# A change to a kernel

A Trainium2 kernel in Tile. Each change is traced through the code before it is run; then its result is given, and at the end why.

## The inputs

From the reference program:

~~~python
D_MODEL = 1024
BATCH = 1
SEQ = 512
DEPTH = 2
N_MIXERS = 3
GLA_HEADS = 4
GLA_DK = D_MODEL // 2 // GLA_HEADS
GLA_DV = D_MODEL // GLA_HEADS
GLA_RANK = 16
GLA_NORMALIZER = 16.0
GLA_CHUNK = 64
GLA_IN = 2 * GLA_HEADS * GLA_DK + 2 * GLA_HEADS * GLA_DV + GLA_RANK
GDN_HEADS = 8
GDN_DK = D_MODEL // GDN_HEADS
GDN_DV = D_MODEL // GDN_HEADS
GDN_CONV = 4
GDN_CHUNK = 64
GDN_CONV_CH = 2 * GDN_HEADS * GDN_DK + GDN_HEADS * GDN_DV
GDN_IN = GDN_CONV_CH + GDN_HEADS * GDN_DV + 2 * GDN_HEADS
SG_WIDTH = D_MODEL
SG_GROUPS = 8
SG_CHUNK = 128
D_FF = ((8 * D_MODEL // 3 + 127) // 128) * 128
FFN_CONV = 3
LN_EPS = 1e-5
RMS_EPS = 1e-6
ALPHA = (2 * DEPTH) ** 0.25
BETA = (8 * DEPTH) ** -0.25
N_GLA_LAYERS = len(range(0, DEPTH, N_MIXERS))
N_GDN_LAYERS = len(range(1, DEPTH, N_MIXERS))
N_SGU_LAYERS = len(range(2, DEPTH, N_MIXERS))
kernel_name = "hybrid_gla_gdn_sgu_convffn_deepnorm"
~~~

The reference program's inputs, by name, type and shape:

~~~text
x: float32 [1, 512, 1024]
gla_w_in: float32 [1, 1024, 3088]
gla_w_gk2: float32 [1, 16, 512]
gla_b_gk: float32 [1, 512]
gla_norm_w: float32 [1, 256]
gla_w_out: float32 [1, 1024, 1024]
gdn_w_in: float32 [1, 1024, 4112]
gdn_conv_w: float32 [1, 4, 3072]
gdn_a_log: float32 [1, 8]
gdn_dt_bias: float32 [1, 8]
gdn_norm_w: float32 [1, 128]
gdn_w_out: float32 [1, 1024, 1024]
sg_w_in: float32 [0, 1024, 2048]
sg_ln_g: float32 [0, 1024]
sg_ln_b: float32 [0, 1024]
sg_w_sp: float32 [0, 8, 128, 128]
sg_b_sp: float32 [0, 8, 128]
sg_w_out: float32 [0, 1024, 1024]
ffn_w_in: float32 [2, 1024, 5632]
ffn_conv_w: float32 [2, 3, 5632]
ffn_w_out: float32 [2, 2816, 1024]
ln_g: float32 [2, 2, 1024]
ln_b: float32 [2, 2, 1024]
~~~

## The kernel

This version passes the check below. Parts that the changes do not touch are left out, as marked.

~~~python
from contextlib import ExitStack
import concourse.bass as bass
import concourse.tile as tile
from concourse import mybir
from concourse.masks import make_identity
from concourse._compat import with_exitstack
F32 = mybir.dt.float32
F32R = mybir.dt.float32r
I32 = mybir.dt.int32
U8 = mybir.dt.uint8
AF = mybir.ActivationFunctionType
ALU = mybir.AluOpType
P = 128
D = 1024
S = 512
NTB = S // P
NC = D // P
DFF = 2816
NF = DFF // P
GH = 4
DH = 8
H0 = 32
ALPHA = 4.0 ** 0.25
FORMS = ("a11", "a22", "a12", "w1", "v2", "v3", "v4")
FOLD_ALL = {"b11": ("a11", 0), "t1": ("w1", 2), "t2": ("v2", 0), "b21": ("a12", 1), "t3": ("v3", 0), "b22": ("v4", 2),
            "t4": ("a22", 0)}
FOLD_NEW = {"b11": "b11", "t1": "b12", "t2": "b22", "b21": "b21", "t3": None, "b22": None, "t4": "b21"}
FOLD = [(n, FOLD_NEW[n], *FOLD_ALL[n]) for n in ("b11", "b21", "t1", "t2", "b22", "t3", "t4")]
LN_EPS = 1e-5
RMS_EPS = 1e-6
GLA_SCALE = 128.0 ** -0.5
GDN_SCALE = 128.0 ** -0.5
GROUPS = ((0, 8), (8, 16), (16, 22))
SLOTS = 45
FFN_SLOTS = 6
FOLDED = 6
AHEAD = 2
RAWB = 3
WB = 4
LOOKAHEAD = 2
TAIL = 4
HEADSTART = 4
INV_DELAY = 31.0
INV_APART = 3.2
CONV_DELAY = 6.0
COLS_DELAY = 64.0
SCORES_APART = 4.0
FIRST_CONVS = 2.0
BASE_PACE = 1.8
RESID_DELAY = 24.0
def c4(t):
    return t.rearrange("p (c i) -> p c i", c=4)
def blk(i, n=P):
    return slice(i * n, i * n + n)
class Trunk:
    def __init__(self, ctx, tc):
        self.tc = tc
        self.nc = nc = tc.nc
        self.n = 0
        ec = ctx.enter_context
        ap = ec(tc.tile_pool(name="acts", bufs=1))
        self.xh = ap.tile([P, NC, S], F32R, name="xh", tag="xh")
        self.xl = ap.tile([P, NC, S], F32R, name="xl", tag="xl")
        self.wp = ec(tc.tile_pool(name="wts", bufs=WB))
        self.hp = ec(tc.tile_pool(name="resid", bufs=2 * NTB))
        self.rp = ec(tc.tile_pool(name="raws", bufs=RAWB))
        self.cp = ec(tc.tile_pool(name="const", bufs=1))
        self.sp = ec(tc.tile_pool(name="small", bufs=4))
        self.pp = ec(tc.tile_pool(name="ps", bufs=8, space=bass.MemoryType.PSUM))
        self.dp = ec(tc.tile_pool(name="scratch", bufs=1, space=bass.MemoryType.DRAM))
        self.mp = None
        self.stage("gla", SLOTS)
        self.resets()
        self.ident = self.keep([P, P], "ident")
        make_identity(nc, self.ident)
        ones = self.keep([P, 32], "one")
        self.one, self.warm, self.eps = (ones[:, i:i + 1] for i in range(3))
        nc.gpsimd.memset(ones, 1.0)
        nc.gpsimd.memset(self.eps, LN_EPS)
        self.h = None
        self.plan = []
        self.issued = 0
        self.loaded = 0
        self.taken = 0
        self.held = 0
        self.look = 1
        self.pin = True
        self.ready = []
        self.dve = 0.0
        self.clk = 0.0
        self.tasks = []
        self.flags = {}
        self.tabled = None
        self.wide = None
        self.block = None
        self.next_block = 0.0
        self.late = []
        self.parts = []
        self.after = ()
        self.first = None
        self.between = None
    def uid(self, s):
        self.n += 1
        return f"{s}_{self.n}"
    def stage(self, name, slots):
        if self.mp is not None:
            self.mp.release()
        self.mp = self.tc.alloc_tile_pool(name=name, bufs=slots, reuse_waits="tile")
    def resets(self):
        self.reset = self.own([P, S], "reset")
        self.nc.vector.memset(self.reset, 1.0)
        self.nc.vector.memset(c4(self.reset)[:, :, 0:1], 0.0)
    def resid(self, s):
        return self.hp.tile([P, S], F32, name=self.uid(s), tag="h")
    def slot(self, s, dt=F32):
        return self.mp.tile([P, S], dt, name=self.uid(s), tag="slot")
    def room(self, s):
        return self.parts.pop(0) if self.parts else self.slot(s, F32R)
    def psum(self, s):
        return self.pp.tile([P, S], F32, name=self.uid(s), tag="bank")
    def small(self, shape, s, dt=F32, bufs=None):
        return self.sp.tile(shape, dt, name=self.uid(s), tag=s, bufs=bufs)
    def own(self, shape, s, dt=F32):
        return self.mp.tile(shape, dt, name=self.uid(s), tag=s, bufs=1)
    def keep(self, shape, s, dt=F32):
        return self.cp.tile(shape, dt, name=self.uid(s), tag=s)
    def spawn(self, gen, delay=0.0):
        self.tasks.append([self.clk + delay, gen])
    def set(self, name, delay=0.0):
        self.flags[name] = self.clk + delay
    def is_set(self, name):
        return name in self.flags and self.flags[name] <= self.clk
    def until(self, name):
        while not self.is_set(name):
            yield 0.4
    def pump(self):
        for t in list(self.tasks):
            if t[0] <= self.clk:
                try:
                    t[0] = self.clk + next(t[1])
                except StopIteration:
                    self.tasks.remove(t)
    def idle(self):
        self.clk = max(self.clk + 0.1, min(t[0] for t in self.tasks))
        self.pump()
    def wait(self, *names):
        while not all(self.is_set(x) for x in names):
            if not self.tasks:
                self.clk += 0.5
            else:
                self.idle()
    def drain(self):
        while self.tasks:
            self.idle()
    def mm(self, out, a, b, start=True, stop=True, joined=False):
        n = 1
        for d in b.shape[1:]:
            n *= d
        self.clk += n * (0.00045 if b.dtype == F32R else 0.00175)
        t = self.nc.tensor.matmul(out, a, b, start=start, stop=stop, skip_group_check=joined)
        if self.pin:
            self.tc.keep_in_program_order(t)
        if n == S:
            self.wide = t
        elif self.block is not None:
            self.behind(t, self.block)
            self.block = None
        return t
    def vec(self, cost, ready=0.0):
        self.dve = max(self.dve, self.clk + 0.2, ready) + cost
        return self.dve
    def tr(self, out, a, n=P):
        self.clk += 0.11
        t = self.nc.tensor.transpose(out, a, self.ident[:n, :n])
        if self.pin:
            self.tc.keep_in_program_order(t)
    def tr4(self, out, a):
        for j in range(4):
            self.tr(out[:, blk(j)], a[:, blk(j)])
    def mm4(self, out, a, b):
        for j in range(4):
            self.mm(out[:, blk(j)], a[:, blk(j)], b[:, blk(j)])
    def block_turn(self, apart):
        while self.clk < self.next_block:
            yield self.next_block - self.clk
        self.next_block = self.clk + apart
        self.block = self.wide
    def plan_fm(self, w, col):
        self.plan.append(("fm", w, col))
    def plan_tm(self, w, row, n, col, slots=False):
        self.plan.append(("tm", w, row, n, col, slots))
    def plan_rep(self, w, col):
        self.plan.append(("rep", w, col))
    def plan_pad(self, pieces):
        self.plan.append(("pad", pieces))
    def plan_out(self, w, row, n, tail=0):
        npair = (n + 1) // 2
        for hf in range(2):
            for cp in range(npair):
                self.plan_tm(w, row + 2 * cp * P, min(2, n - 2 * cp), hf * S, hf == 1 and cp >= npair - tail)
    def plan_fold(self, w, f0, f1):
        group = {"w": w, "f0": f0, "m": (f1 - f0) // 2}
        for name, quarter, _, _ in FOLD:
            for i in range(0, group["m"], 2):
                self.plan.append(("fold", group, name, quarter, i))
    @staticmethod
    def in_slots(item):
        return item[0] == "tm" and item[5]
    def issue(self, item):
# ... lines 210 to 216 left out
        raw = self.rp.tile([P, 1024], F32, name=self.uid("raw"), tag="raw")
        used = 1024
        if item[0] == "fm":
            _, w, col = item
            r3 = raw.rearrange("p (c f) -> p c f", c=NC)
            w3 = w[:, col:col + P].rearrange("(c p) f -> p c f", p=P)
            step = NC if self.issued else NC // 2
            for c in range(0, NC, step):
                (nc.sync if self.issued else nc.scalar).dma_start(r3[:, c:c + step, :], w3[:, c:c + step, :])
        else:
            _, w, row, n, col, _ = item
# ... lines 228 to 240 left out
        wh = self.wp.tile([P, 1024], F32R, name=self.uid("wh"), tag="wh")
        wl = self.wp.tile([P, 1024], F32R, name=self.uid("wl"), tag="wl")
# ... lines 243 to 254 left out
    def issue_rep(self, w, col):
        nc = self.nc
        raw = self.rp.tile([P, 1024], F32, name=self.uid("raw"), tag="raw")
        r3 = raw[:, :P].rearrange("p (c f) -> p c f", c=NC)
        nc.sync.dma_start(r3, w[:, col:col + 16].rearrange("(c p) f -> p c f", p=P))
        self.held += 1
        wt = self.wp.tile([P, 1024], F32R, name=self.uid("wh"), tag="wh").rearrange("p (c f) -> p c f", c=NC)
        w5 = wt[:, :, :96].rearrange("p c (r t f) -> p c r t f", r=3, t=2)
        src = r3.unsqueeze(2).to_broadcast([P, NC, 3, 16])
        self.opening(nc.scalar.copy(w5[:, :, :, 0, :], src),
                     nc.vector.tensor_sub(w5[:, :, :, 1, :], src, w5[:, :, :, 0, :]))
        return wt[:, :, :96]
    def issue_pad(self, pieces):
        nc = self.nc
        raw = self.rp.tile([P, 1024], F32, name=self.uid("raw"), tag="raw")
        r3 = raw[:, :S].rearrange("p (c f) -> p c f", c=NC)
        nc.gpsimd.memset(raw[:, :S], 0.0)
        for w, col, n, at in pieces:
            nc.sync.dma_start(r3[:, :, at:at + n], w[:, col:col + n].rearrange("(c p) f -> p c f", p=P))
        self.held += 1
        wt = self.wp.tile([P, 1024], F32R, name=self.uid("wh"), tag="wh").rearrange("p (c f) -> p c f", c=NC)
        self.split_out(wt[:, :, :64], wt[:, :, 64:], r3)
        self.vec(0.62)
        return wt
    def fold_load(self, group, quarter, i):
        w, m = group["w"], group["m"]
        n = min(2, m - i)
        if quarter == "b21":
            t = self.rp.tile([P, 1024], F32, name=self.uid("raw"), tag="raw")
        else:
            t = self.mp.tile([P, 1024], F32, name=self.uid(quarter), tag="folded", bufs=FOLDED)
        col = (int(quarter[2]) - 1) * S
        rows = w.rearrange("(c p) f -> p c f", p=P)
        c0 = group["f0"] + 2 * i + int(quarter[1]) - 1
        src = rows[:, c0:c0 + 2 * n - 1:2, col:col + S]
        self.nc.sync.dma_start(t[:, :n * S].rearrange("p (j f) -> p j f", j=n), src)
        group[quarter, i] = t
    def issue_fold(self, group, name, quarter, i):
        nc = self.nc
# ... lines 294 to 302 left out
        wh = self.wp.tile([P, 1024], F32R, name=self.uid("wh"), tag="wh")
        wl = self.wp.tile([P, 1024], F32R, name=self.uid("wl"), tag="wl")
# ... lines 305 to 307 left out
    def prefetch(self):
        while self.issued < min(len(self.plan), self.taken + self.look):
            self.load_ahead(self.issued + 1)
            item = self.plan[self.issued]
            if self.held == WB and not self.in_slots(item):
                break
            self.ready.append(self.issue(item))
            self.issued += 1
        self.load_ahead(self.taken + self.look + AHEAD)
    def load_ahead(self, until):
        self.loaded = max(self.loaded, self.issued)
        while self.loaded < min(len(self.plan), until) and self.plan[self.loaded][0] == "fold":
            _, group, _, quarter, i = self.plan[self.loaded]
            if quarter:
                self.fold_load(group, quarter, i)
            self.loaded += 1
    def weight(self):
        self.taken += 1
        self.prefetch()
        return self.ready.pop(0)
    def spend(self):
        self.held -= 1
        self.prefetch()
    def fm_mms(self, ps, w, lo, hi, late=False):
        o = ps[:, lo:hi]
        if not isinstance(w, list):
            m = w.shape[2]
            for c in range(NC):
                for i, x in enumerate((self.xh, self.xl)):
                    self.mm(ps[:m, lo:hi], w[:, c, :m], x[:, c, lo:hi], c + i == 0, c + i == NC)
                if c % 2:
                    self.pump()
            return
        if late:
# ... lines 342 to 344 left out
            else:
                order = (0, 0, xh), (0, 0, xl), (1, 0, xh), (1, 0, xl), (0, 1, xh), (1, 1, xh)
            for n, (i, part, x) in enumerate(order):
                for c in range(4):
                    self.mm(o, w[i][part][:, blk(c)], x[:, 4 * i + c, lo:hi], n + c == 0, n == 5 and c == 3)
                if n == 2 and self.between:
                    self.between()
# ... lines 352 to 355 left out
        for c in range(NC):
            xh, xl = self.xh[:, c, lo:hi], self.xl[:, c, lo:hi]
            wh, wl = (t[:, blk(c % 4)] for t in w[c // 4])
            self.mm(o, wh, xh, c == 0, False)
            self.mm(o, wh, xl, False, False)
            self.mm(o, wl, xh, False, c == NC - 1)
            if c % 2:
                self.pump()
    def fm_items(self, items):
        start = 0 if all(self.is_set(("x", tb)) for tb in range(NTB)) else HEADSTART
        first = items[:start]
        ws, banks = [], []
        for turn, half in enumerate((0, 1) if first else ()):
            self.wait(("x", 2 * half), ("x", 2 * half + 1))
            for i, f in enumerate(first):
                if not turn:
                    ws.append(self.weight())
                    banks.append(self.psum("fm"))
                self.fm_mms(banks[i], ws[i], half * 256, half * 256 + 256, self.pin and not turn and i < 2)
                if turn:
                    self.spend()
# ... lines 377 to 383 left out
    def tm_terms(self, ps, ah, al, wh, wl, first, last, joined=False):
        self.mm(ps, ah, wh, first, False, joined)
        self.mm(ps, ah, wl, False, False, joined)
        self.mm(ps, al, wh, False, last, joined)
    def tm_half(self, a, n, tail, done, slots=False, pieces=1):
        npair = (n + 1) // 2
        ps = [[self.psum("tm") for _ in range(pieces if tb == NTB - 1 else 1)] for tb in range(NTB)]
        def terms(tb, cp, w, piece=None):
            for i in range(len(ps[tb])) if piece is None else (piece,):
                cols = blk(i, S // len(ps[tb]))
                for j in range(min(2, n - 2 * cp)):
                    c = 2 * cp + j
                    self.tm_terms(ps[tb][i][:, cols], *a(c, tb), *(t[:, cols] for t in w[j]), c == 0, c == n - 1)
            self.pump()
# ... lines 398 to 414 left out
    def x_tm(self, done):
        a = lambda c, tb: (self.xh[:, c, blk(tb)], self.xl[:, c, blk(tb)])
        self.tm_half(a, NC, 1, done)
# ... lines 418 to 477 left out
    def exp_ln_table(self):
        load = self.nc.scalar.preload_act_table_set("natural_log_exp_and_others")
        self.tc.keep_in_program_order(load)
        self.table(load)
    def behind(self, ins, other):
        self.tc.add_manual_dep(
            ins.ins, other.ins.name,
            mybir.DependencyInfo(mybir.DependencyClass.NoSync, mybir.DependencyReason.DATA), reason="order")
    def table(self, ins):
        if self.tabled is not None:
            self.behind(ins, self.tabled)
        self.tabled = ins
    def split_out(self, dst_h, dst_l, src):
        return self.nc.scalar.copy(dst_h, src), self.nc.vector.tensor_sub(dst_l, src, dst_h)
    def opening(self, *parts):
        if self.first is not None:
            for ins, other in zip(parts, self.first):
                self.behind(ins, other)
        self.first = parts
    def rsqrt(self, y, x, n):
        nc = self.nc
        t = self.small([P, n], f"rs_t{n}", bufs=2)
        yi = y.bitcast(I32)
        nc.vector.tensor_single_scalar(yi, x.bitcast(I32), 1, op=ALU.logical_shift_right)
        nc.vector.tensor_scalar(yi, yi, -1.0, float(0x5F3759DF), op0=ALU.mult, op1=ALU.add)
        nc.vector.tensor_scalar_mul(x, x, -0.5)
        for _ in range(3):
            nc.vector.tensor_mul(t, y, x)
            nc.vector.tensor_mul(t, t, y)
            nc.vector.scalar_tensor_tensor(y, t, 1.5, y, ALU.add, ALU.mult)
    def columns(self, specs):
        loads = []
        for i, (rows, n, dst) in enumerate(specs):
            if i % 4 == 0:
                t = self.slot("rows")
# ... lines 513 to 516 left out
        ps, at = self.psum("cols"), 0
# ... lines 518 to 520 left out
        at = 0
        for _, n, dst in loads:
            self.nc.vector.tensor_copy(dst, ps[:, at:at + n])
            at += n
    def x_part(self, tb, hf):
        ps = self.psum("xT")
        self.tr4(ps, self.h[tb][hf])
        xs = (slice(None), slice(4 * hf, 4 * hf + 4), blk(tb))
        parts = self.split_out(self.xh[xs], self.xl[xs], c4(ps))
        if hf:
            self.set(("x", tb))
        return parts
    def load_x(self, x):
        nc = self.nc
        self.h = [[self.resid("h") for _ in range(2)] for _ in range(NTB)]
        def load(tb, hf):
            nc.sync.dma_start(self.h[tb][hf], x[blk(tb), blk(hf, S)])
            self.set(("h", tb, hf))
# ... lines 539 to 542 left out
        self.look = 0
        self.tc.keep_in_program_order(nc.scalar.copy(self.warm, self.one))
        ps = self.psum("warm")
        for _ in range(2):
# ... lines 547 to 559 left out
        def between():
            self.opening(*self.x_part(1, 1))
            self.look = 1
            self.prefetch()
            for tb in range(2, NTB):
                for hf in range(2):
                    load(tb, hf)
            self.look = LOOKAHEAD
        self.between = between
        def second():
            for tb in range(2, NTB):
                for hf in range(2):
                    self.last = self.x_part(tb, hf)
                yield 1.2
            for t, row in self.late:
                nc.gpsimd.tensor_copy(t[:, :1], self.xl[:, NC - 1, S - 1:].bitcast(F32))
                nc.gpsimd.dma_start(t, row.partition_broadcast(P))
        self.spawn(second(), 7.0)
    def ln_consts(self, g, b):
        self.lg, self.lb = self.keep([P, 4 * NC], "lg"), self.keep([P, 4 * NC], "lb")
        self.keep([P, 24], "pad")
        self.specs = [(w.rearrange("i j (c p) -> (i j c) p", p=P), 4 * NC, t)
                      for w, t in ((g, self.lg), (b, self.lb))]
    def ln_begin(self, li, g, b):
        self.li = li
        self.gb = None
        self.gb_rows = (g, b)
        for tb in range(NTB):
            self.flags.pop(("x", tb), None)
    def ln_gb(self, room=None):
        if self.gb is None:
            self.gb = []
            for src in self.gb_rows:
                for hf in range(2):
                    t = room.pop(0) if room else self.slot("gb")
                    self.nc.sync.dma_start(t, src[blk(hf, S)].partition_broadcast(P))
                    self.gb.append(t)
        return self.gb
    def sqrt_table(self):
        load = self.nc.scalar.preload_act_table_set("sqrt_and_others")
        self.tc.keep_in_program_order(load)
        self.table(load)
# ... lines 602 to 617 left out
    def ln(self, tb, spill=False):
# ... lines 619 to 629 left out
        for hf in range(2):
# ... lines 631 to 641 left out
            else:
                nc.scalar.copy(self.xh[xs], c4(xf))
            nc.vector.tensor_sub(self.xl[xs], c4(xf), self.xh[xs])
            ready = self.vec(0.7, self.clk + (2.6 if hf else 0.0))
# ... lines 646 to 664 left out
        def center(mv):
            for hf in range(2):
                nc.vector.scalar_tensor_tensor(h[hf], h[hf], mv[:, 0:1], gb[hf], ALU.subtract, ALU.mult)
# ... lines 668 to 688 left out
        def affine():
            for hf in range(2):
                for tb in range(NTB):
                    t = self.h[tb][hf]
                    nc.vector.tensor_mul(t, t, gb[hf])
                    nc.vector.tensor_add(t, t, gb[2 + hf])
                    self.set(("h", tb, hf))
                    yield 1.8
        self.spawn(affine(), 9.0)
    def ffn_plan(self, w_in, w_out):
        for f0, f1 in GROUPS:
            for f in range(f0, f1):
                self.plan_fm(w_in, f * P)
                self.plan_fm(w_in, DFF + f * P)
            if f1 < NF:
                self.plan_fold(w_out, f0, f1)
            else:
                for hf in range(2):
                    for f in range(f0, f1, 2):
                        self.plan_tm(w_out, f * P, min(2, f1 - f), hf * S, True)
    def ffn_consts(self, conv_w):
        cw = self.keep([P, 6 * NF], "ffn_cw" + str(len(self.specs)))
        rows = conv_w.rearrange("k (b p) -> (k b) p", p=P)
        n = 4 * NF
        self.specs += [(rows[:n], n, cw[:, :n]), (rows[n:], 2 * NF, cw[:, n:])]
        return cw
    def ffn_conv(self, ps, cw, b, a):
        nc = self.nc
        tap = lambda k: cw[:, k * 2 * NF + b:k * 2 * NF + b + 1]
        nc.scalar.activation(a, ps, AF.Identity, scale=tap(2))
        for d in (1, 2):
            nc.vector.scalar_tensor_tensor(a[:, d:], ps[:, :S - d], tap(2 - d), a[:, d:], ALU.mult, ALU.add)
        return a
    def ffn(self, cw, li, g, b, final, out=False):
        nc = self.nc
        self.stage(f"ffn{li}", FFN_SLOTS)
        fine = lambda: tuple(self.mp.tile([P, 1792], F32R, name=self.uid(n), tag=n, bufs=4) for n in ("fh", "fl"))
        for gi, (f0, f1) in enumerate(GROUPS):
            act, items, forms = {}, [], []
            last = gi == len(GROUPS) - 1
            if last:
                self.parts = [t[:, blk(i, S)] for _ in range(4) for t in fine() for i in range(3)]
                for _ in range(FOLDED):
                    t = self.mp.tile([P, 1024], F32, name=self.uid("b"), tag="folded", bufs=FOLDED)
                    self.parts += [t[:, blk(i, S)].bitcast(F32R) for i in range(2)]
            for f in range(f0, f1):
                def gate(ps, f=f):
                    a = self.ffn_conv(ps, cw, f, self.slot("conv"))
                    nc.scalar.activation(a, a, AF.Gelu)
                    act[f] = a
                def up(ps, f=f, f1=f1):
                    odd = (f - f0) % 2
                    if not odd:
                        t = self.mp.tile([P, 2048], F32, name=self.uid("form"), tag="form", bufs=2)
# ... lines 743 to 760 left out
                def plain(ps, f=f, f1=f1):
                    u = self.ffn_conv(ps, cw, NF + f, self.slot("conv"))
                    nc.vector.tensor_mul(u, u, act.pop(f))
                    t = self.room("gh"), self.room("gl")
                    self.split_out(*t, u)
                    forms.append(t)
                    if f == f1 - 3:
                        self.look = 5
                items += [gate, plain if last else up]
            self.fm_items(items)
            if last:
                self.drain()
                self.ln_begin(li, g, b)
                if out:
                    t = self.mp.tile([P, 2048], F32, name=self.uid("form"), tag="form", bufs=2)
# ... lines 776 to 781 left out
    def folded(self, forms, first):
# ... lines 783 to 787 left out
        def update(name, r, ps):
            low, high = (r, 0), (r, 1)
            top, right = (2 + r, 0), (2 + r, 1)
            at, op = {"b11": (top, ALU.add), "t1": (high, ALU.add), "t2": (right, ALU.subtract), "b21": (top, ALU.add),
                      "t3": (high, ALU.subtract), "b22": (right, ALU.add), "t4": (low, ALU.add)}[name]
            tb, hf = at
            h = self.h[tb][hf]
# ... lines 795 to 802 left out
        for name, _, form, at in FOLD:
# ... lines 804 to 820 left out
    def split_y(self, y, hf, sg):
        for tb in range(NTB):
            ps = self.psum("yT")
            self.tr4(ps, sg[tb][hf])
            y[tb][hf] = t = self.slot("yh", F32R), self.slot("yl", F32R)
            self.split_out(*t, ps)
            self.set(("y", tb, hf), 1.5)
    def gates(self, nw, width, sg):
        nc = self.nc
        r = S // width
        for hf in range(2):
            def done(tb, ps, hf=hf):
                t = self.slot("sg")
                nc.scalar.activation(t, ps, AF.Silu)
                t3 = t.rearrange("p (r d) -> p r d", r=r)
                nc.vector.tensor_mul(t3, t3, nw.unsqueeze(1).to_broadcast([P, r, width]))
                sg[tb][hf] = t
                self.set(("sg", tb, hf), 2.0)
            self.x_tm(done)
    def gla_plan(self, w_in, w_out):
        for hd in range(GH):
            self.plan_fm(w_in, hd * P)
            self.plan_fm(w_in, 512 + hd * P)
            if hd == 0:
                self.plan_rep(w_in, 3072)
        for base in (1024, 2048):
            for hf in range(2):
                for cp in range(NC // 2):
                    self.plan_tm(w_in, 2 * cp * P, 2, base + hf * S)
        self.plan_out(w_out, 0, NC, TAIL)
    def gla_consts(self, w_gk2, b_gk, norm_w):
        nc = self.nc
        self.gk2 = self.own([96, S], "gk2", F32R)
        def factor():
            raw = self.slot("gk")
            nc.gpsimd.tensor_copy(raw[:, :1], self.xl[:, NC - 1, 255:256].bitcast(F32))
            for i in range(6):
                nc.gpsimd.dma_start(raw[16 * i:16 * i + 16, :], w_gk2)
            yield 8.0
            yield from self.until(("x", NTB - 1))
            self.behind(nc.scalar.copy(self.gk2, raw[:96, :]), self.last[0])
            self.behind(nc.vector.tensor_sub(self.gk2[32:64, :], raw[32:64, :], self.gk2[32:64, :]), self.last[1])
        self.spawn(factor(), 3.0)
# ... lines 864 to 874 left out
    def gla(self, li, g, b):
# ... lines 876 to 880 left out
        for _ in range(GH):
# ... lines 882 to 884 left out
        def lr_done(ps):
            self.exp_ln_table()
            nc.scalar.copy(lr[:96, :], ps[:96, :])
            nc.vector.tensor_sub(lr[64:96, :], ps[64:96, :], lr[64:96, :])
            for hd in range(GH):
                self.spawn(prepare(hd), 4.0 + 6.0 * hd)
        def qk_done(ps, hd, which):
            t = self.slot("qk")
            if which == 0:
                nc.scalar.mul(t, ps, GLA_SCALE)
                q[hd] = t
            else:
                nc.scalar.copy(t, ps)
                k[hd] = t
                self.set(("qk", hd), 1.0)
        def prepare(hd):
            ps = self.psum("z")
            self.mm(ps, self.gk2[:, blk(hd)], lr[:96, :])
            z, na = self.slot("z"), self.slot("na")
            nc.scalar.activation(z, ps, AF.Identity, bias=self.b_gk[:, hd:hd + 1])
# ... lines 905 to 959 left out
        def turn(hd):
            pk = self.psum("kt")
            self.tr4(pk, prep[hd][3])
            kts[hd] = self.slot("kt")
            nc.scalar.copy(kts[hd], pk)
        def core(hd):
            yield from self.until(("prep", hd))
# ... lines 967 to 970 left out
            for ck in range(4):
                early, late = blk(2 * ck, 64), blk(2 * ck + 1, 64)
                self.mm(pa[:64, early], ke[:, early], qe[:, early])
                self.mm(pa[64:, late], ke[:, late], qe[:, late])
                self.mm(pa[:64, late], cx[:, early], cx[:, late])
            scr = sct[hd]
            for rows, cols in ((slice(0, 64), slice(0, P)), (slice(64, P), slice(64, P))):
# ... lines 978 to 985 left out
            yield 2.0
            vh, v0 = hd // 2, (hd % 2) * 256
            yield from self.until(("v", 3, vh))
            if hd > 0:
                yield from self.until(("outs", hd - 1))
            kt, kts[hd] = kts[hd], None
            vv = [v[ck][vh][:, v0:v0 + 256] for ck in range(4)]
            st, o[hd] = ([self.slot(s), self.slot(s)] for s in ("state", "o"))
            half = lambda t, ck: t[ck // 2][:, blk(ck % 2, 256)]
            pd = [self.psum("ds") for _ in range(2)]
            for ck in range(3):
                self.mm(half(pd, ck), kt[:, blk(ck)], vv[ck])
            for ck in range(3):
                if ck == 0:
                    nc.vector.tensor_copy(half(st, ck), half(pd, ck))
                else:
                    nc.vector.scalar_tensor_tensor(half(st, ck), half(st, ck - 1), dec[:, ck:ck + 1], half(pd, ck),
                                                   ALU.mult, ALU.add)
            yield 1.2
            self.set(("outs", hd))
            po = [self.psum("o") for _ in range(2)]
            for ck in range(4):
                self.mm(half(po, ck), scr[:, blk(ck)], vv[ck], True, ck == 0)
                if ck > 0:
                    self.mm(half(po, ck), qd[:, blk(ck)], half(st, ck - 1), False, True)
            for i in range(2):
                nc.scalar.copy(o[hd][i], po[i])
            for ck in range(4):
                nc.scalar.activation(half(po, ck), half(po, ck), AF.Square, accum_out=ss[:, hd, ck:ck + 1])
            yield 1.0
            prep[hd] = None
# ... lines 1017 to 1035 left out
        for hf in range(2):
            def v_done(tb, ps, hf=hf):
                v[tb][hf] = t = self.slot("v")
                nc.scalar.copy(t, ps)
                self.set(("v", tb, hf), 2.4)
            self.x_tm(v_done)
# ... lines 1042 to 1045 left out
    def mixer_out(self, y, li, g, b, final=None):
        self.ln_begin(li, g, b)
        def a(c, tb):
            hf = c // 4
            self.wait(("y", tb, hf))
            return tuple(t[:, blk(c % 4)] for t in y[tb][hf])
        self.out_proj(a, NC, True, self.ln)
    def gdn_plan(self, w_in, w_out):
        for hd in range(DH):
            if hd == HEADSTART:
                self.plan_pad([(w_in, 4096, 8, 0), (w_in, 4104, 8, H0)])
            self.plan_fm(w_in, 1024 + hd * P)
        for base in (2048, 0):
            for hd in range(DH):
                self.plan_fm(w_in, base + hd * P)
        for hf in range(2):
            for cp in range(NC // 2):
                self.plan_tm(w_in, 2 * cp * P, 2, 3072 + hf * S)
        self.plan_out(w_out, 0, NC, TAIL)
    def gdn_consts(self, conv_w, a_log, dt_bias, norm_w):
        nc = self.nc
        self.gdn_cw = self.keep([P, 96], "gdn_cw")
        self.specs.append((conv_w.rearrange("k (b p) -> (k b) p", p=P), 96, self.gdn_cw))
        self.gdn_nw = self.keep([P, P], "gdn_nw")
        self.late.append((self.gdn_nw, norm_w))
        self.gdn_al = self.keep([P, 2], "gdn_al")
        nc.gpsimd.dma_start(self.gdn_al[H0:H0 + 8, 0:1], a_log.unsqueeze(1))
        nc.gpsimd.dma_start(self.gdn_al[H0:H0 + 8, 1:2], dt_bias.unsqueeze(1))
    def gdn_conv(self, ps, b, a):
        nc = self.nc
        tap = lambda k: self.gdn_cw[:, k * 24 + b:k * 24 + b + 1]
        nc.scalar.activation(a, ps, AF.Identity, scale=tap(3))
        for d in (1, 2, 3):
            self.conv = nc.vector.scalar_tensor_tensor(a[:, d:], ps[:, :S - d], tap(3 - d), a[:, d:],
                                                       ALU.mult, ALU.add)
        self.table(nc.scalar.activation(a, a, AF.Silu))
        return a
    def gdn(self, li, g, b):
# ... lines 1084 to 1100 left out
        def ba_done(ps):
            self.exp_ln_table()
            z, na = self.slot("z"), self.slot("na")
            nc.scalar.copy(z[:64, :], ps[64:, :])
            nc.vector.tensor_add(z[:64, :], z[:64, :], ps[:64, :])
            self.table(nc.scalar.activation(ba[:8, :], z[:8, :], AF.Exp, scale=-1.0))
# ... lines 1107 to 1145 left out
        def squares(hd):
            for i in (hd, hd + 1):
                pt = self.psum("qT")
                self.tr4(pt, q[i])
                for ck in range(4):
                    nc.scalar.activation(pt[:, blk(ck)], pt[:, blk(ck)], AF.Square, accum_out=ssq[:, 0, i, ck:ck + 1])
                self.set(("ssq", 0, i))
        def k_done(ps, hd):
            k[hd] = self.gdn_conv(ps, 8 + hd, self.resid("conv"))
            if hd % 2:
                delay = CONV_DELAY + (FIRST_CONVS if hd < HEADSTART else 0.0)
                self.spawn(k_task(hd - 1), delay)
                self.spawn(k_task(hd), delay)
        def q_done(ps, hd):
            q[hd] = self.gdn_conv(ps, hd, self.slot("conv"))
            if hd % 2:
                self.spawn(q_task(hd - 1), CONV_DELAY)
        def k_task(hd):
            pg = self.psum("pg")
            self.mm4(pg, k[hd], k[hd])
            am[hd] = a = self.slot("am")
            nc.scalar.copy(a, pg)
            dg = self.slot("dg")
            nc.gpsimd.affine_select(c4(dg), c4(a), pattern=[[0, 4], [1, P]], compare_op=ALU.is_equal,
# ... lines 1170 to 1185 left out
                u = hd // 4 * 64 + qq * 16 + hd % 4 * 4
                (nc.gpsimd, nc.sync)[qq % 2].dma_start(self.dblk[u:u + 4].rearrange("c j i -> j c i"), c4(a)[r, :, r])
            self.set(("am", hd), 2.0)
        def q_task(hd):
            squares(hd)
            for i in (hd, hd + 1):
                yield from self.until(("am", i))
            for i in (hd, hd + 1):
                pq = self.psum("pq")
                self.mm4(pq, k[i], q[i])
                nc.vector.tensor_mul(pj[i], pj[i], pq)
                nc.gpsimd.affine_select(c4(pj[i]), c4(pj[i]), pattern=[[0, 4], [1, P]], compare_op=ALU.is_ge,
                                        fill=0.0, base=0, channel_multiplier=-1)
                self.set(("pj", i), 2.0)
        tt = self.mp.tile([P, 2 * S], F32, name=self.uid("tt"), tag="tt", bufs=1)
        m2 = self.mp.tile([P, 2 * S], F32, name=self.uid("m2"), tag="m2", bufs=1)
        t3 = tt.rearrange("p (i c) -> p i c", i=32)
        m3 = m2.rearrange("p (j i) -> p j i", j=32)
        nc.gpsimd.memset(tt, 0.0)
        nc.gpsimd.memset(tt[:, 0:1024:33], 1.0)
        def base():
            for hd in range(DH):
                yield from self.until(("am", hd))
            yield 2.0
            nc.sync.dma_start(m2, self.dblk.rearrange("u j i -> u (j i)"))
            yield 4.0
            tmp = self.mp.tile([P, 256], F32, name=self.uid("tmp"), tag="tmp", bufs=1)
            for j in range(31):
                n, m = 31 - j, j + 1
                tv = tmp[:, :n * m].rearrange("p (i c) -> p i c", i=n)
                nc.vector.tensor_tensor(tv, m3[:, j, j + 1:].unsqueeze(2).to_broadcast([P, n, m]),
                                        t3[:, j, :m].unsqueeze(1).to_broadcast([P, n, m]), ALU.mult)
                nc.vector.tensor_add(t3[:, j + 1:, :m], t3[:, j + 1:, :m], tv)
                if j % 3 == 2:
                    yield BASE_PACE
            nc.vector.tensor_copy(m2.rearrange("p (c i) -> p c i", c=32), t3.rearrange("p i c -> p c i"))
            nc.sync.dma_start(self.dinv.rearrange("u c i -> u (c i)"), m2)
            nc.sync.dma_start(self.dinvt.rearrange("u i c -> u (i c)"), tt)
            for pair in range(4):
                t = self.slot("T")
                t8 = t.rearrange("p (u i) -> p u i", u=8)
                nc.gpsimd.memset(t8[:32, :, 32:], 0.0)
                for hd in (2 * pair, 2 * pair + 1):
                    rm[hd] = self.slot("rm")
                    nc.gpsimd.memset(rm[hd], 0.0)
                for qq in range(4):
                    rw = blk(qq, 32)
                    u = pair // 2 * 64 + qq * 16 + pair % 2 * 8
                    if qq < 3:
                        nc.sync.dma_start(t8[rw, :, blk(qq % 2, 32)],
                                          self.dinvt[u:u + 8].rearrange("u i c -> i u c"))
                    for i in range(2):
                        (nc.sync, nc.gpsimd)[qq % 2].dma_start(
                            c4(rm[2 * pair + i])[rw, :, rw],
                            self.dinv[u + 4 * i:u + 4 * i + 4].rearrange("c j i -> j c i"))
                parts.append(t8)
                if pair == 0:
                    self.spawn(inverses(), INV_DELAY)
                yield 4.5
        parts = []
        def inverses():
            low, up = slice(0, 32), slice(32, 64)
            units = [(i, ck, 4 * i + ck) for i in range(2) for ck in range(4)]
            views = {}
            def views_of(pair):
                if pair not in views:
                    both = (2 * pair, 2 * pair + 1)
                    views[pair] = ([c4(am[hd]) for hd in both], [c4(rm[hd]) for hd in both], parts[pair], self.slot("V"))
                return views[pair]
            def quarter(k):
                if k < 4:
                    a, _, t8, vs = views_of(k)
                    pv = [self.psum("V") for _ in range(2)]
                if k > 0:
                    _, r, t0, v0 = views_of(k - 1)
                    pr = [self.psum("R") for _ in range(2)]
                for i, ck, u in units:
                    w = blk(u, 32)
                    for n, o in ((0, 0), (1, 64)):
                        m = slice(o + 32, o + 64)
                        if k < 4:
                            self.mm(pv[n][m, w], a[i][o:o + 32, ck, m], t8[o:o + 32, u, low])
                        if k > 0:
                            self.mm(pr[n][o:o + 32, w], v0[m, w], r[i][m, ck, m])
                    if k > 0:
                        self.mm(pr[0][up, w], r[i][up, ck, up], v0[up, w])
                if k < 4:
                    nc.scalar.copy(vs[up, :256], pv[0][up, :256])
                    nc.vector.tensor_copy(vs[96:, :256], pv[1][96:, :256])
                if k > 0:
                    nc.scalar.copy(t0[up, :, low], pr[0][up, :256].rearrange("p (u i) -> p u i", u=8))
                    for n, o in enumerate((0, 64)):
                        for i in range(2):
                            nc.vector.tensor_copy(r[i][o:o + 32, :, o + 32:o + 64],
                                                  pr[n][o:o + 32, blk(i)].rearrange("p (c i) -> p c i", c=4))
            def half(k):
                if k < 4:
                    a, _, t8, vs = views_of(k)
                    pv = self.psum("V")
                if k > 0:
                    _, r, _, v0 = views_of(k - 1)
                    pr = self.psum("R")
                for i, ck, u in units:
                    w = blk(u, 64)
                    if k < 4:
                        self.mm(pv[64:, w], a[i][:64, ck, 64:], t8[:64, u, :])
                    if k > 0:
                        self.mm(pr[:64, w], v0[64:, w], r[i][64:, ck, 64:])
                if k < 4:
                    nc.scalar.copy(vs[64:, :], pv[64:, :])
                if k > 0:
                    for i in range(2):
                        nc.vector.tensor_copy(r[i][:64, :, 64:], pr[:64, blk(i, 256)].rearrange("p (c i) -> p c i", c=4))
                        am[2 * k - 2 + i] = None
                        self.set(("rm", 2 * k - 2 + i), 1.0)
            for step, k in ((quarter, 0), (quarter, 1), (quarter, 2), (half, 0), (quarter, 3), (half, 1), (quarter, 4),
                            (half, 2), (half, 3), (half, 4)):
                yield from self.block_turn(INV_APART)
                step(k)
                yield 0.1
        vc = [None, None]
        def v_done(ps, hd):
            vc[hd % 2] = self.gdn_conv(ps, 16 + hd, self.slot("conv"))
            if hd % 2:
                self.spawn(v_task(list(vc), hd - 1), 2 * CONV_DELAY)
        def norms(which, to):
            for hd in range(DH):
                yield from self.until(("ssq", which, hd))
            yield 2.0
            x = self.small([P, 32], "gd_x")
            nc.vector.tensor_scalar_add(x, ssq[:, which].rearrange("p h c -> p (h c)"), RMS_EPS)
            y = to.rearrange("p h c -> p (h c)")
            self.rsqrt(y, x, 32)
            if which:
                nc.vector.scalar_tensor_tensor(y, x, -2.0, y, ALU.mult, ALU.mult)
            self.set(("norms", which), 3.0)
        def v_task(t, hd):
            g, h = divmod(hd, 4)
            if h == 0:
                yield from self.until(("norms", 1))
                v[g] = [self.slot("v") for _ in range(4)]
                self.set(("room", g))
            else:
                yield from self.until(("room", g))
            for i in range(2):
                pt = self.psum("vT")
                self.tr4(pt, t[i])
                for ck in range(4):
                    nc.scalar.mul(v[g][ck][:, blk(h + i)], pt[:, blk(ck)], rk[:, hd + i, ck:ck + 1])
                self.set(("v", hd + i), 1.0)
            yield 0.0
        ss, r2 = keep("gd_ss"), keep("gd_r2")
        sg = [[None, None] for _ in range(NTB)]
        y = [[None, None] for _ in range(NTB)]
        def chain(g):
            heads = [(blk(h), 4 * g + h) for h in range(4)]
            for _, hd in heads:
                yield from self.until(("v", hd))
                yield from self.until(("rm", hd))
                yield from self.until(("pj", hd))
            yield from self.until("decays")
            s = self.slot("state")
            for ck in range(4):
                sl, one = blk(ck), slice(ck, ck + 1)
                vv = yy = v[g][ck]
                if ck > 0:
                    ps = self.psum("ks")
                    for w, hd in heads:
                        self.mm(ps[:, w], k[hd][:, sl], s[:, w])
                    yy = self.slot("yy")
                    for w, hd in heads:
                        nc.vector.scalar_tensor_tensor(yy[:, w], ps[:, w], neb[:, hd, one], vv[:, w],
                                                       ALU.mult, ALU.add)
                    yield 1.2
                ps = self.psum("vn")
                for w, hd in heads:
                    self.mm(ps[:, w], rm[hd][:, sl], yy[:, w])
                vn = self.slot("vn")
                for w, hd in heads:
                    nc.scalar.mul(vn[:, w], ps[:, w], bp[:, hd, one])
                if ck < 3:
                    ps = self.psum("kT")
                    kd = self.slot("kd")
                    for w, hd in heads:
                        self.tr(ps[:, w], k[hd][:, sl])
                    for w, hd in heads:
                        nc.scalar.mul(kd[:, w], ps[:, w], ebl[:, hd, one])
                if ck > 0:
                    ps = self.psum("qs")
                    for w, hd in heads:
                        self.mm(ps[:, w], q[hd][:, sl], s[:, w])
                    for w, hd in heads:
                        nc.vector.tensor_scalar_mul(vv[:, w], ps[:, w], eb[:, hd, one])
                yield 1.4
                if ck < 3:
                    ps = self.psum("s")
                    for w, hd in heads:
                        self.mm(ps[:, w], kd[:, w], vn[:, w])
                    if ck == 0:
                        nc.vector.tensor_copy(s, ps)
# ... lines 1386 to 1390 left out
                for w, hd in heads:
                    self.mm(ps[:, w], pj[hd][:, sl], vn[:, w])
                if ck == 0:
                    nc.vector.tensor_copy(vv, ps)
# ... lines 1395 to 1413 left out
        def finish(hf):
            for tb in range(NTB):
                yield from self.until(("sg", tb, hf))
            yield from self.until(("r2", hf))
            for tb in range(NTB):
                t = sg[tb][hf]
                for hd in range(4 * hf, 4 * hf + 4):
                    w = blk(hd % 4)
                    nc.vector.scalar_tensor_tensor(t[:, w], v[hf][tb][:, w], r2[:, hd, tb:tb + 1], t[:, w],
                                                   ALU.mult, ALU.mult)
            yield 2.4
            self.split_y(y, hf, sg)
# ... lines 1426 to 1463 left out
):
# ... lines 1465 to 1469 left out
    t.hd = t.dp.tile([S, D], F32, name="hd", tag="hd")
    t.dblk = t.dp.tile([P, 32, 32], F32, name="dblk", tag="dblk")
    t.drow = t.dp.tile([DH, S], F32, name="drow", tag="drow")
    t.dinv = t.dp.tile([P, 32, 32], F32, name="dinv", tag="dinv")
    t.dinvt = t.dp.tile([P, 32, 32], F32, name="dinvt", tag="dinvt")
# ... lines 1475 to 1486 left out
_INS = ['x', 'gla_w_in', 'gla_w_gk2', 'gla_b_gk', 'gla_norm_w', 'gla_w_out', 'gdn_w_in', 'gdn_conv_w', 'gdn_a_log',
        'gdn_dt_bias', 'gdn_norm_w', 'gdn_w_out', 'ffn_w_in', 'ffn_conv_w', 'ffn_w_out', 'ln_g', 'ln_b']
_OUTS = [((1, 512, 1024), 'float32')]
def kernel(**inputs):
# ... lines 1491 to 1497 left out
    for name in _INS:
        a = _np.ascontiguousarray(inputs[name])
        arrays[f"in_{name}_dram"] = a
        args.append(nc.dram_tensor(f"in_{name}_dram", a.shape, _mybir.dt.from_np(a.dtype), kind="ExternalInput").ap())
    for i, (shape, dtype) in enumerate(_OUTS):
        dt = _mybir.dt.from_np(_np.dtype(dtype))
        args.append(nc.dram_tensor(f"out_{i}_dram", shape, dt, kind="ExternalOutput").ap())
# ... lines 1505 to 1510 left out
~~~

## The check

Each version is built for the chip and then run in the instruction-level simulator with its race detector on. The run must end, and the outputs must be finite and agree with the reference within bounds. A version can fail by a data race, a semaphore race, a deadlock, NaN or inf, wrong values, a read of memory that it has not written, or a refusal by the build. The simulator fills memory that was never written with NaN and refuses most reads of bytes that still belong to an earlier tile. Tile gives a tile its slot at its first write; tiles of one tag take their slots in the order in which the code first writes them, while other ready work may be reordered; a deadlock over slots is found when the kernel is built.

## Change 1, to the kernel above

~~~diff
--- before.py
+++ after.py
@@ -40,7 +40,7 @@
 LOOKAHEAD = 2
 TAIL = 4
 HEADSTART = 4
-INV_DELAY = 31.0
+INV_DELAY = 32.0
 INV_APART = 3.2
 CONV_DELAY = 6.0
 COLS_DELAY = 64.0
@@ -1253,55 +1253,57 @@
                     views[pair] = ([c4(am[hd]) for hd in both], [c4(rm[hd]) for hd in both], parts[pair], self.slot("V"))
                 return views[pair]
             def quarter(k):
+                ps = self.psum("VR")
                 if k < 4:
                     a, _, t8, vs = views_of(k)
-                    pv = [self.psum("V") for _ in range(2)]
                 if k > 0:
                     _, r, t0, v0 = views_of(k - 1)
-                    pr = [self.psum("R") for _ in range(2)]
+                    pu = self.psum("VR")
+                pv, pr = ps[:, 256:], ps[:, :256]
                 for i, ck, u in units:
                     w = blk(u, 32)
-                    for n, o in ((0, 0), (1, 64)):
+                    for o in (0, 64):
                         m = slice(o + 32, o + 64)
                         if k < 4:
-                            self.mm(pv[n][m, w], a[i][o:o + 32, ck, m], t8[o:o + 32, u, low])
+                            self.mm(pv[m, w], a[i][o:o + 32, ck, m], t8[o:o + 32, u, low])
                         if k > 0:
-                            self.mm(pr[n][o:o + 32, w], v0[m, w], r[i][m, ck, m])
+                            self.mm(pr[o:o + 32, w], v0[m, w], r[i][m, ck, m])
                     if k > 0:
-                        self.mm(pr[0][up, w], r[i][up, ck, up], v0[up, w])
+                        self.mm(pu[up, w], r[i][up, ck, up], v0[up, w])
                 if k < 4:
-                    nc.scalar.copy(vs[up, :256], pv[0][up, :256])
-                    nc.vector.tensor_copy(vs[96:, :256], pv[1][96:, :256])
+                    nc.scalar.copy(vs[up, :256], pv[up, :])
+                    nc.vector.tensor_copy(vs[96:, :256], pv[96:, :])
                 if k > 0:
-                    nc.scalar.copy(t0[up, :, low], pr[0][up, :256].rearrange("p (u i) -> p u i", u=8))
-                    for n, o in enumerate((0, 64)):
+                    nc.scalar.copy(t0[up, :, low], pu[up, :256].rearrange("p (u i) -> p u i", u=8))
+                    for o in (0, 64):
                         for i in range(2):
                             nc.vector.tensor_copy(r[i][o:o + 32, :, o + 32:o + 64],
-                                                  pr[n][o:o + 32, blk(i)].rearrange("p (c i) -> p c i", c=4))
+                                                  pr[o:o + 32, blk(i)].rearrange("p (c i) -> p c i", c=4))
             def half(k):
+                ps = self.psum("VR")
                 if k < 4:
                     a, _, t8, vs = views_of(k)
-                    pv = self.psum("V")
                 if k > 0:
                     _, r, _, v0 = views_of(k - 1)
-                    pr = self.psum("R")
                 for i, ck, u in units:
                     w = blk(u, 64)
                     if k < 4:
-                        self.mm(pv[64:, w], a[i][:64, ck, 64:], t8[:64, u, :])
+                        self.mm(ps[64:, w], a[i][:64, ck, 64:], t8[:64, u, :])
                     if k > 0:
-                        self.mm(pr[:64, w], v0[64:, w], r[i][64:, ck, 64:])
+                        self.mm(ps[:64, w], v0[64:, w], r[i][64:, ck, 64:])
                 if k < 4:
-                    nc.scalar.copy(vs[64:, :], pv[64:, :])
+                    nc.scalar.copy(vs[64:, :], ps[64:, :])
                 if k > 0:
                     for i in range(2):
-                        nc.vector.tensor_copy(r[i][:64, :, 64:], pr[:64, blk(i, 256)].rearrange("p (c i) -> p c i", c=4))
+                        nc.vector.tensor_copy(r[i][:64, :, 64:], ps[:64, blk(i, 256)].rearrange("p (c i) -> p c i", c=4))
                         am[2 * k - 2 + i] = None
                         self.set(("rm", 2 * k - 2 + i), 1.0)
-            for step, k in ((quarter, 0), (quarter, 1), (quarter, 2), (half, 0), (quarter, 3), (half, 1), (quarter, 4),
-                            (half, 2), (half, 3), (half, 4)):
+            for k in range(7):
                 yield from self.block_turn(INV_APART)
-                step(k)
+                if k < 5:
+                    quarter(k)
+                if k > 1:
+                    half(k - 2)
                 yield 0.1
         vc = [None, None]
         def v_done(ps, hd):
~~~

### Trace

1. The diff, hunk by hunk.
- Hunk 1: `INV_DELAY` 31.0 to 32.0; it moves the spawn of `inverses()` on the trace-time clock.
- Hunk 2a, `quarter`: four PSUM tiles (`pv[0..1]`, `pr[0..1]`) become `ps`, split as `pv = ps[:, 256:]` and `pr = ps[:, :256]`, plus `pu` for the `up` product. All carry tag "bank".
- Hunk 2b, `half`: `pv` and `pr` become one tile `ps`, partitions 64: and :64.
- Hunk 2c, the schedule: ten steps become seven turns, `quarter(k)` for k<5 then `half(k - 2)` for k>1.

2. `INV_DELAY`. `inverses()` is spawned after pair 0, and `base` appends one `t8` to `parts` per `yield 4.5`. Pairs 1 to 3 are emitted about 13.5 clock units later. The first turn comes at 32, so `parts[pair]` and `rm[hd]` exist as Python objects when `views_of` asks for them.

3. Shapes. `psum` returns `[P, S]` fp32: 512 × 4 B = 2 KiB, one bank. `pv` and `pr` have 256 columns each. `w = blk(u, 32)` runs from 0:32 (u=0) to 224:256 (u=7), inside both views. `pv[up, :]` is 32 × 256, matching `vs[up, :256]`. `pr[o:o + 32, blk(i)]` covers 0:128 and 128:256. In `half`, `blk(7, 64)` is 448:512. All indices are in range, and the PSUM readers are ScalarE and VectorE only.

4. Writers before readers. `pv[32:64]` is written at o=0 and `pv[96:128]` at o=64, for all eight u, when k<4; both copies sit under `k < 4`. `pr[0:32]`, `pr[64:96]` and `pu[up, :256]` are written under `k > 0` and read under `k > 0`. In `half`, `ps[64:]` is written and read under k<4, `ps[:64]` under k>0. No unwritten byte is read.

5. Written-bits. `mm` defaults to `start=True, stop=True`, so each matmul is a group of one. The Trainium skill, "PSUM — Partial Sum Buffer", states that the first-matmul flag clears bits and leaves data alone. Nothing accumulates here, so shared banks keep their values.

6. Schedule by hand.
- Turn 0: q0. Turn 1: q1. Turn 2: q2, h0. Turn 3: q3, h1. Turn 4: q4, h2. Turn 5: h3. Turn 6: h4.
- `half(k)` reads `t8[:64, u, :]` of pair k, whose `t0[up, :, low]` is written in `quarter(k + 1)`: h0 needs q1, h3 needs q4, both earlier.
- `half(k)` overwrites `vs[64:, :]` of pair k, last read as `v0[m, w]` in `quarter(k + 1)`, emitted a turn before.
- `half(k)` reads `r[i][64:, ck, 64:]` of pair k−1, completed in `quarter(k)`.
- `am[2k-2+i] = None` comes at h1 for pair 0, after its views are cached.
The data order holds on every turn.

7. Which array tile each matmul uses. The Trainium skill, "TensorE: Matmul & The Clock Gate", states that the row position comes from the start partition of the SBUF operands and the column position from the output's start partition. It also states that matmuls in different row groups run concurrently, starting about 4 ns apart. In `quarter`, for one unit:
- o=0, `pv[32:64, w]`: operands `a[i][0:32]`, `t8[0:32]`, row tile 0.
- o=0, `pr[0:32, w]`: operands `v0[32:64]`, `r[i][32:64]`, row tile 32.
- o=64, `pv[96:128, w]`: operands at 64:96, row tile 64.
- o=64, `pr[64:96, w]`: operands at 96:128, row tile 96.
- `pu[up, w]`: operands at 32:64, row tile 32.

In the passing code each bank received one row tile: `pv[0]` 0, `pv[1]` 64, `pr[1]` 96, and `pr[0]` 32 for both of its writers. After the change all four row tiles write the one bank of `ps`.

8. Is there an order between those writes? Turn 0, k=0, u=0: `mm(pv[32:64, 0:32], ...)` from row tile 0 is followed at once by `mm(pv[96:128, 0:32], ...)` from row tile 64, into the same bank. Their regions are disjoint, so no data dependence joins them. `behind` adds a `NoSync` edge, to `self.block` only. Tile gives two TensorE instructions queue order and no wait, which is not enough across row tiles of one bank. In-order start and in-order end still let the two overlap in time. No semaphore separates them.

9. Do the differing quadrants close it? Inside `ps` of `quarter` the output quadrants are Q1 (row 0), Q0 (row 32), Q3 (row 64), Q2 (row 96), so no two row tiles share a bank × quadrant. The PSUM page cited in step 5 carries two statements. Collisions between engines were measured clean across quadrants, and the TensorE pair was measured failing within one bank × quadrant. The vendor rule it quotes allows column tiles to share a bank on disjoint partitions, but says different row tiles cannot access one bank at the same time, with no quadrant exception, and leaves the synchronisation to software. The clean measurements do not cover two TensorE writes. The stated rule is therefore broken, first at turn 0, then with four row tiles at turns 1 to 3, and with rows 32 and 96 at turn 4.

10. `half`. `ps[64:, w]` takes operands at `[:64]`, row tile 0; `ps[:64, w]` takes operands at `[64:]`, row tile 64. For k=1 to 3 these alternate in one bank, eight times per call, where the passing code used two banks. This is the same pattern as step 8. h0 and h4 have one row tile each and are clear of it.

11. Evacuation. `nc.scalar.copy(vs[up, :256], pv[up, :])` and `nc.vector.tensor_copy(vs[96:, :256], pv[96:, :])` now read one bank from two engines. Tile serialises same-bank pairs of different engines within a tile, so waits are emitted. The copies into `r[i][o:o+32, :, o+32:o+64]` touch rows that this quarter's matmuls do not read at those columns.

12. Slots. A turn holds at most `ps`, `pu` and the `ps` of `half`: three banks of eight, against four for one earlier `quarter`. Each is released by copies that depend only on earlier work. The "V" slots are still first written in pair order. `("rm", hd)` flags are set at h1 to h4. Lines of `chain` and of the closing spawns of `gdn` are left out and are not relied on.

13. Weighing. Values, bounds, written bytes and slots all check out. The one fault found is the unsynchronised TensorE writes from different row tiles into one bank, present on every schedule from the first unit of `quarter(0)`. The doubt is granularity: the outputs lie in different quadrants, and a detector working per bank × quadrant would let them through, in which case the version passes. The forecast is a PSUM bank conflict reported as a data race, with a pass as the next most likely outcome.

Verdict before the run: it fails with a data race (chance of passing: 36 in 100).

### Result

The version passed the check. It also gave the right result on a Trainium2 chip.

## Why change 1 passed

A near version failed with a data race:

~~~text
PsumBankConflict: PSUM bank conflict (core 0): PE WRITE(VR_974_6393) and the earlier PE WRITE(VR_974_6393) both use PSUM bank 5, partitions 32-63, and nothing orders them: the earlier instruction is PE instruction #3525 and engine PE is only synchronized with PE instructions through #3516. PSUM collision: two Tensor Engine matmuls from different row tiles (stationary operands at SBUF partitions 0 and 32, tiling mode 32x32) write the same PSUM bank quadrant (partitions 32-63 and 32-63) without ordering. The PE array runs different row tiles of one tiling mode concurrently; on trn2 this is NRT error 1004 (PSUM_COLLISION) at 4 or more fp32 columns per matmul and silently wrong sums at 1-2 colum [cut]
~~~

From that version to this one:

~~~diff
--- before.py
+++ after.py
@@ -1259,4 +1259,5 @@
                 if k > 0:
                     _, r, t0, v0 = views_of(k - 1)
+                    pu = self.psum("VR")
                 pv, pr = ps[:, 256:], ps[:, :256]
                 for i, ck, u in units:
@@ -1269,10 +1270,10 @@
                             self.mm(pr[o:o + 32, w], v0[m, w], r[i][m, ck, m])
                     if k > 0:
-                        self.mm(pr[up, w], r[i][up, ck, up], v0[up, w])
+                        self.mm(pu[up, w], r[i][up, ck, up], v0[up, w])
                 if k < 4:
                     nc.scalar.copy(vs[up, :256], pv[up, :])
                     nc.vector.tensor_copy(vs[96:, :256], pv[96:, :])
                 if k > 0:
-                    nc.scalar.copy(t0[up, :, low], pr[up, :].rearrange("p (u i) -> p u i", u=8))
+                    nc.scalar.copy(t0[up, :, low], pu[up, :256].rearrange("p (u i) -> p u i", u=8))
                     for o in (0, 64):
                         for i in range(2):
~~~

The version holds because no bank × quadrant gets unordered TensorE writes from two row tiles. In `quarter`, `ps` receives `pv[32:64]` from row tile 0, `pr[0:32]` from 32, `pv[96:128]` from 64 and `pr[64:96]` from 96. In `half`, `ps[64:, w]` comes from row tile 0 and `ps[:64, w]` from row tile 64.

The fifth product, `r[i][up, ck, up]` with `v0[up, w]`, is row tile 32 writing partitions 32-63. `pu = self.psum("VR")` gives it a separate bank. The near version wrote it to `pr[up, w]`, the quadrant of `ps` that `pv[m, w]` fills at o=0 from row tile 0. Its message names partitions 32-63, stationary operands at partitions 0 and 32 and tiling mode 32x32, and in the code that writes `VR` tiles only this pair fits. Disjoint columns (256: against :256) and program order did not help.

The deciding rule comes from the message: different row tiles of one tiling mode must not write one bank quadrant unordered. The Trainium skill, "PSUM — Partial Sum Buffer", reports that collision as measured per bank × quadrant, but the vendor sentence it quotes forbids the whole bank, which is wider than the message. The check accepted this layout with right values, and the chip run gave the right result on hardware too.

The trace in hindsight. Step 9 went wrong. It listed the four output quadrants correctly and found that "no two row tiles share a bank × quadrant", then concluded "The stated rule is therefore broken". It assumed that the vendor's bank-wide sentence sets the unit of the check, although the only TensorE-pair collision that the cited page reports as measured lies within one bank × quadrant. Steps 10 and 13 inherited this. Step 8 had already taken the whole bank as the unit, when it called queue order "not enough across row tiles of one bank"; for different quadrants the check asked for no more.

The printed code pointed to the quadrant: `pu` separates exactly the one product whose output partitions, 32-63, would have met another row tile's. Step 7 listed `pu[up, w]` without asking what it avoids.

Step 11 is right: the copies into `r[i][o:o + 32, :, o + 32:o + 64]` hit blocks off the diagonal, while the matmuls read `r[i][m, ck, m]`. The other counts (256 columns, three banks per turn, the seven-turn order) recount correctly.

To carry over. When small matmuls are merged into one PSUM tile, list for each the row tile (operand start partition) and the output quadrant. The check reported two row tiles writing one bank quadrant even at disjoint columns, and passed four row tiles writing four different quadrants of one bank.
